# A change to a kernel

A Trainium2 kernel in raw Bass. Each change is traced through the code before it is run; then its result is given, and at the end why.

## The inputs

From the reference program:

~~~python
D_MODEL = 1024
BATCH = 1
SEQ = 512
DEPTH = 2
GRID_W = 64
CTX_LEN = 256
HA = 4
DA = 64
HB = 8
NOPE_B = 64
ROPE_B = 32
V_B = 64
Q_RANK = 256
KV_RANK = 128
HC = 8
KVC = 2
G_C = HC // KVC
DC = 64
WINDOW = 128
BRANCH_W = 512
N_BRANCH = 3
Q_BLOCK = 128
D_FF = 2816
CONV_W = 3
ROPE_BASE = 10000.0
EPS = 1e-6
NEG_INF = -1e30
N_MOD = 6
MLA_SCALE = (NOPE_B + ROPE_B) ** -0.5
IN_WIDTHS = (HA * 2 * DA, HA * 2 * DA, HA * 2 * DA, Q_RANK, KV_RANK, ROPE_B, HC * DC, KVC * DC, KVC * DC)
IN_SPLITS = tuple(int(v) for v in np.cumsum(IN_WIDTHS)[:-1])
N_IN = int(sum(IN_WIDTHS))
MIX_WIDTH = D_MODEL
SSD_HEADS = 8
SSD_HEAD_DIM = 64
SSD_INNER = SSD_HEADS * SSD_HEAD_DIM
SSD_GROUPS = 2
SSD_STATE = 128
SSD_CONV = 4
SSD_CHUNK = 256
SSD_XBC = SSD_INNER + 2 * SSD_GROUPS * SSD_STATE
SC_HEADS = 4
SC_HEAD_DIM = 64
SC_WIDTH = SC_HEADS * SC_HEAD_DIM
SC_CONV = 3
NSA_HEADS = 4
NSA_HEAD_DIM = 64
NSA_WIDTH = NSA_HEADS * NSA_HEAD_DIM
NSA_KV = NSA_HEAD_DIM
CMP_BLOCK = 32
NEG = -1e30
def setup_inputs(seed=0):
    out = dict(first_inputs(seed))
    for name, value in second_inputs(seed + 1).items():
        if name != "x":
            out[name + "_2"] = value
    return out
def setup_inputs(seed=0):
    import zlib
    import numpy as np
    out = dict(_drawn_inputs(seed))
    spreads = {}
    factors = {'g_norm1': 8.0,
     'lam': 5.02,
     'g_diff': 8.0,
     'g_cq': 8.0,
     'g_ckv': 8.0,
     'sink': 8.0,
     'b_gate': 8.0,
     'g_norm2': 3.742,
     'conv_b': 3.916,
     'ssd_d_2': 5.028,
     'ssd_norm_w_2': 3.178,
     'cmp_k_pos_2': 64.0,
     'cmp_v_pos_2': 29.553,
     'ffn_norm_w_2': 3.112,
     'ffn_conv_b_2': 3.179,
     'final_norm_w_2': 8.738,
     'cmp_k_w1_2': 3.162,
     'cmp_k_w2_2': 3.18}
    for name, (base, spread) in spreads.items():
        noise = np.random.default_rng([zlib.crc32(name.encode()), seed]).standard_normal(out[name].shape)
        drawn = base * np.exp(spread * noise) if base else spread * noise
        out[name] = jnp.asarray(drawn.astype(out[name].dtype))
    for name, factor in factors.items():
        out[name] = (out[name] * factor).astype(out[name].dtype)
    return out
~~~

## The kernel

This version passes the check below. Parts that the changes do not touch are left out, as marked.

~~~python
from contextlib import ExitStack, nullcontext
import numpy as np
import concourse.bass as bass
from concourse import mybir
F32 = mybir.dt.float32
F32R = mybir.dt.float32r
ALU = mybir.AluOpType
ACT = mybir.ActivationFunctionType
AX = mybir.AxisListType
P = 128
D = 1024
KT = D // P
LAT, CTX = 512, 256
T = CTX + LAT
LATC, CTXC = (CTX, T), (0, CTX)
# ... lines 16 to 18 left out
FF_TILES = 22
# ... lines 20 to 27 left out
        self.sem, self.base = sem, 0
# ... lines 29 to 32 left out
def column(v):
    return np.ascontiguousarray(np.asarray(v).reshape(-1, P).T)
# ... lines 35 to 39 left out
ADA_WITH = {"diff": 48, "up": 10, "window": 22}
ADA_RING = 3
class Scope:
    def __init__(self, k, ctx):
        k.scopes += 1
        self.k, self.ctx, self.number = k, ctx, k.scopes
    def sbuf(self, name, *shape, dtype=F32):
        return self.ctx.enter_context(self.k.nc.sbuf_tensor(f"{name}_{self.number}", list(shape), dtype))
class Core:
    def __init__(self, nc, ctx, inp, out, sources, small_at, tables_at):
        self.nc, self.inp, self.out = nc, inp, out
        self.sources, self.small_at, self.tables_at = sources, small_at, tables_at
        self.next_panel = self.ahead = 0
        self.scopes = 0
        with_ctx = Scope(self, ctx)
        self.stream = with_ctx.sbuf("residual_stream", P, KT, T)
        self.ring = with_ctx.sbuf("weight_ring", P, RING, SLOT)
        self.probs = with_ctx.sbuf("probs", P, 4, T)
        self.small = with_ctx.sbuf("small_vectors", P, inp["small"].shape[1])
        self.basics = with_ctx.sbuf("ones_and_identity", P, 2, P)
        self.mods = with_ctx.sbuf("modulations", P, DEPTH, 48, 2)
        self.gains = with_ctx.sbuf("norm_gains", P, 2, KT, 2)
        self.scalars = with_ctx.sbuf("scalars", P, 64)
# ... lines 63 to 66 left out
        def signal(name):
            self.signals[name] = Signal(ctx.enter_context(nc.semaphore(name)))
            return self.signals[name]
# ... lines 70 to 96 left out
        self.output_ready = signal("output_ready")
        self.output_stored = signal("output_stored")
        self.gates_ready = signal("gates_ready")
        self.gate_product = signal("gate_product")
        self.vector_link = signal("vector_link")
        self.pool_link = signal("pool_link")
        self.matrix_ready = signal("matrix_ready")
        self.column_ready = signal("column_ready")
        self.decay_argument = signal("decay_argument")
        self.decay_ready = signal("decay_ready")
        self.weights_ready = signal("weights_ready")
        self.constants_loaded = signal("constants_loaded")
# ... lines 109 to 114 stand in the diff
        self.panel_landed = [ctx.enter_context(nc.semaphore(f"panel_landed_{s}")) for s in range(RING)]
    def table(self, name):
        if name in ("ones", "ident"):
            return self.basics[:, int(name == "ident"), :]
        at, width = self.tables_at[name]
        return self.tables[:, at:at + width]
    def vec(self, name):
        at, width = self.small_at[name]
        return self.small[:, at:at + width]
    def slot(self, n):
        return self.ring[:, n % RING, :]
    def landed(self, n):
# ... lines 127 to 144 left out
def prepare(k):
    nc = k.nc
    lams = k.probs[:, 1, 0:DEPTH * 4 * 64].rearrange("p (a b c) -> p a b c", a=DEPTH, b=4)
    with nc.Block() as block:
        @block.sync
        def _(sp):
# ... lines 151 to 154 left out
            sp.dma_start(k.stream[:, :, :], k.inp["tokens"]).then_inc(k.tokens_loaded.sem, 16)
# ... lines 156 to 160 left out
        def _(dve):
# ... lines 162 to 175 left out
            for l in range(DEPTH):
# ... lines 177 to 179 left out
                dve.tensor_scalar(k.scalars[:, 10 + l:11 + l], k.vec(f"g_diff{l}"), 1.0 - LAM_INIT[l], None,
                                  ALU.mult).then_inc(k.prep_vector.sem, 1)
                dve.tensor_scalar(k.scalars[:, 16 + 8 * l:24 + 8 * l], k.vec(f"sink{l}"), 8.0, None,
# ... lines 183 to 192 left out
def modulation_rows(k, dve, first, count):
    scratch = k.scratch.rearrange("p a b -> p (a b)")
    done = 0
    for n in range(first, first + count):
        l, tile = divmod(n, 48)
        dve.wait_ge(k.ada_landed[n % ADA_RING], 16 * (n // ADA_RING + 1))
        for s in range(2):
            if done >= 3:
                dve.wait_ge(*k.modulated(done - 2))
            at = D * (done % 3)
            dve.scalar_tensor_tensor(scratch[:, at:at + D], k.ada_slot(n), 1.0, k.cond[:, s, :], ALU.mult,
# ... lines 204 to 207 left out
    for l in range(DEPTH):
        a, b = max(first - 48 * l, 0), min(first + count - 48 * l, 48)
        if a < b:
            bias = k.vec(f"b_ada{l}")[:, a:b].unsqueeze(2).to_broadcast([P, b - a, 2])
            dve.tensor_tensor(k.mods[:, l, a:b, :], k.mods[:, l, a:b, :], bias, ALU.add).then_inc(
                k.modulated.sem, 1)
            done += 1
    return done
def load_modulations(k, pool, first, count):
    for n in range(count):
        pool.wait_ge(*k.modulated(2 * (n + 1)))
        k.load_ada(pool, first + n + ADA_RING)
def modulated_gains(k, dve, l, which):
    at = 8 + 24 * which
    gain = k.vec(f"g_norm{which + 1}{l}").unsqueeze(2).to_broadcast([P, KT, 2])
# ... lines 223 to 229 stand in the diff
    ranges_of = ranges if isinstance(ranges[0], list) else [ranges] * len(groups)
    before = [sum(len(ranges_of[h]) for h in range(g)) for g in range(len(groups) + 1)]
    tiles_before = [sum(len(ranges_of[h]) * len(groups[h]) for h in range(g)) for g in range(len(groups) + 1)]
    R = len(ranges_of[0])
# ... lines 234 to 240 stand in the diff
                sp.wait_ge(*k.modulated(2 * (ada - ADA_RING)))
                for n in range(RING):
                    k.load_panel(sp, n)
        @block.gpsimd
        def _(pool):
            if ada:
                load_modulations(k, pool, 0, ada)
            subtract_ahead(k, pool, ahead)
        @block.scalar
        def _(act):
            if ada:
                act.wait_ge(*k.tokens_loaded(16))
            n = 0
            for t in range(len(groups) + 1):
                for src, _, _, _ in () if summed or t == len(groups) else groups[t]:
# ... lines 256 to 264 left out
                if not summed:
                    act.wait_ge(*k.squares_summed(sum(len(group) for group in groups[:g + 1])))
# ... lines 267 to 272 left out
            split_ahead(k, act, ahead)
            for q, (g, i, (src, dst, gain, shift)) in enumerate(flat):
                if split:
                    act.wait_ge(*k.scaled_ready(q + 1))
                    if shifted:
                        rounded = act.activation(split[0][q], dst, ACT.Identity, bias=shift(ranges_of[0][0][2]))
                    else:
                        rounded = act.activation(split[0][q], dst, ACT.Copy)
                    rounded.then_inc(k.high_ready.sem, 1)
                elif shifted:
                    for s, (a, b, which) in enumerate(ranges_of[0]):
                        act.wait_ge(*k.scaled_ready(R * q + s + 1))
                        act.activation(dst[:, a:b], dst[:, a:b], ACT.Identity, bias=shift(which))
        @block.tensor
        def _(pe):
            n = 0
            for g, group in enumerate(() if summed else groups):
                if g >= 2:
                    pe.wait_ge(*k.deviation_ready(before[g - 1]))
                for i in range(len(group)):
                    pe.wait_ge(*k.squares_ready(n + 1))
                    for s, (a, b, _) in enumerate(ranges_of[g]):
                        last = pe.matmul(k.psum[:, sums(g, s), 0:b - a], k.table("ones"),
                                         k.probs[:, n % 2, a:b], start=(i == 0), stop=(i == len(group) - 1))
# ... lines 297 to 299 left out
        def _(dve):
            if ada:
                done = modulation_rows(k, dve, 0, ada)
# ... lines 303 to 306 left out
            for g, group in enumerate(groups):
# ... lines 308 to 312 left out
                dve.wait_ge(*k.inverse_ready(before[g + 1]))
                if modulation:
                    dve.wait_ge(*k.gains_ready(1))
                for src, dst, gain, _ in group:
                    for a, b, which in ranges_of[g]:
                        dve.scalar_tensor_tensor(dst[:, a:b], src[:, a:b], gain(which), k.probs[:, 3, a:b],
                                                 ALU.mult, ALU.mult).then_inc(k.scaled_ready.sem, 1)
            for q, (_, _, (_, dst, _, _)) in enumerate(flat if split else ()):
                dve.wait_ge(*k.high_ready(ahead + q + 1))
                high = split[0][q].bitcast(F32)
                if shifted:
                    rest = dve.scalar_tensor_tensor(split[1][q], dst, flat[q][2][3](ranges_of[0][0][2]), high,
# ... lines 325 to 342 stand in the diff
    k.next_ada += ada
    through = [max(q + 1 for q, job in enumerate(jobs) if job[0] == panel) for panel in range(count)]
    def bank(q):
        return k.psum[0:jobs[q][2], q % 8, 0:jobs[q][3]]
    with nc.Block() as block:
        @block.sync
        def _(sp):
            for panel in range(count):
                sp.wait_ge(*k.product_ready(through[panel]))
                k.load_panel(sp, n0 + panel + RING)
        @block.gpsimd
        def _(pool):
            load_modulations(k, pool, ada0, ada)
# ... lines 356 to 374 left out
        if ada:
            @block.vector
            def _(dve):
                k.summed = modulation_rows(k, dve, ada0, ada)
    k.ends(product_ready=len(jobs), product_stored=len(jobs), modulated=k.summed if ada else 0)
def triple(stationary, moving):
    return [(stationary[0], moving[0]), (stationary[0], moving[1]), (stationary[1], moving[0])]
def split_tiles(k, sources, highs, lows):
    with k.nc.Block() as block:
        @block.scalar
        def _(act):
            split_ahead(k, act, 1)
            for source, high in zip(sources, highs):
                act.activation(high, source, ACT.Copy).then_inc(k.high_ready.sem, 1)
# ... lines 389 to 392 left out
        def _(dve):
            for n, (source, high, low) in enumerate(zip(sources, highs, lows)):
                dve.wait_ge(*k.high_ready(n + 2))
                dve.tensor_tensor(low, source, high.bitcast(F32), ALU.subtract).then_inc(k.low_ready.sem, 1)
    k.ends(high_ready=len(sources), low_ready=len(sources))
def split_high(k, act, n0, panel, width, busy):
    act.wait_ge(*k.landed(n0 + panel))
    if busy is not None:
        act.wait_ge(*busy)
    act.activation(k.splits[0][:, (n0 + panel) % RING, 0:width], k.slot(n0 + panel)[:, 0:width],
                   ACT.Copy).then_inc(k.high_ready.sem, 1)
def split_low(k, dve, n0, r, width, ready):
    s = (n0 + r) % RING
    dve.wait_ge(*ready)
    dve.tensor_tensor(k.splits[1][:, s, 0:width], k.ring[:, s, 0:width],
                      k.splits[0][:, s, 0:width].bitcast(F32), ALU.subtract).then_inc(k.low_ready.sem, 1)
def split_ahead(k, act, count):
    for panel in range(count):
        split_high(k, act, k.next_panel, panel, KT * P, None)
    k.ahead = count
def subtract_ahead(k, pool, count):
    for panel in range(count):
        split_low(k, pool, k.next_panel, panel, KT * P, k.high_ready(panel + 1))
def take_ahead(k):
    ahead, k.ahead = k.ahead, 0
    return ahead
# ... lines 419 to 421 left out
def project_split(k, jobs, count, width):
    nc = k.nc
    n0 = k.stage_panel = k.take_panels(count)
    ahead = take_ahead(k)
# ... lines 426 to 432 left out
    with nc.Block() as block:
# ... lines 434 to 437 left out
        def _(sp):
            for panel in range(count):
                sp.wait_ge(*k.low_ready(panel + 1))
                k.load_panel(sp, n0 + panel + RING)
        @block.tensor
        def _(pe):
            at = -1
            for q, (panel, pairs, cols, _) in enumerate(jobs):
                if panel != at:
                    pe.wait_ge(*k.low_ready(panel + 1))
# ... lines 448 to 458 left out
        def _(act):
            if not ahead:
# ... lines 461 to 486 left out
        def _(dve):
            if not ahead:
                split_low(k, dve, n0, 0, width(0), k.high_ready(1))
            at, conv = -1, 0
            for q, (panel, _, _, store) in enumerate(jobs):
                if panel != at:
                    at = panel
                    if panel + 1 < count:
                        split_low(k, dve, n0, panel + 1, width(panel + 1), k.high_ready(panel + 2))
# ... lines 496 to 506 left out
    k.ends(product_ready=len(jobs), product_stored=len(jobs) - convs, high_ready=count, low_ready=count,
# ... lines 508 to 510 left out
def feature_jobs(panel, m0, width, moving, tiles, target, ranges, kt=KT, rows=P):
# ... lines 512 to 531 left out
def copy_tiles(k, pairs):
    act_pairs, dve_pairs, pool_pairs = pairs[0::3], pairs[1::3], pairs[2::3]
    with k.nc.Block() as block:
# ... lines 535 to 546 left out
def token_jobs(panel, at, width, cols, moving, target, tokens, kt=KT):
    return [(panel, lambda w, t=t: [
        (moving(c)[:, t * P:(t + 1) * P], w[:, c * width + at:c * width + at + cols]) for c in range(kt)],
        P, cols, copy_to(target(t)), kt) for t in tokens]
def rope(k, tiles):
# ... lines 552 to 554 left out
    with nc.Block() as block:
# ... lines 556 to 583 left out
def attention(k, units, scale, jobs=(), count=0):
# ... lines 585 to 611 left out
    with nc.Block() as block:
# ... lines 613 to 619 left out
        def _(pe):
            for t in range(U + lag + 1):
                if t < U:
                    for j, segments in enumerate(units[t]["maps"]):
# ... lines 624 to 626 left out
                        for (a, b), pairs in segments:
                            for i, (stationary, moving) in enumerate(pairs):
                                last = pe.matmul(scores(m, T)[:, a:b] if b <= T else None, stationary, moving,
# ... lines 630 to 662 left out
        def _(dve):
# ... lines 664 to 669 left out
            for t in range(U + lag + 1):
                if t < U:
                    for j in range(M):
                        m, unit = M * t + j, units[t]
                        dve.wait_ge(*k.scores_ready(m + 1))
                        for at, mask in unit["add"]:
                            view = scores(m, T)[:, at:at + mask.shape[1]]
                            link(dve.tensor_tensor(view, view, mask, ALU.add))
                        link(dve.tensor_reduce(maxima[m % 4], scores(m, unit["keys"]), AX.X, ALU.max))
                        if unit["sink"] is None:
# ... lines 680 to 685 left out
                if 0 <= u < U:
                    unit = units[u]
                    for j in range(M):
# ... lines 689 to 691 left out
                        if unit["sink"] is not None:
                            link(dve.tensor_tensor(sums[m % 4], sums[m % 4], sinks[m % 4], ALU.add))
                        if unit["keep"] is not None:
# ... lines 695 to 698 left out
                        if unit["gate"] is not None:
# ... lines 700 to 722 left out
        def _(act):
            for t in range(U + lag):
                if t < U:
                    for j in range(M):
# ... lines 727 to 730 left out
                        if unit["sink"] is not None:
# ... lines 732 to 749 left out
def merge(k, l, mixed, highs, lows, merged, context):
    nc, count = k.nc, 24
    n0 = k.take_panels(count)
    ahead = take_ahead(k)
    array = k.sources[n0][0]
    R = 2 if context else 1
    width, gate_width = 12 * P, KT * P
    bias = k.vec(f"b_gate{l}")
    regions = [(0, LATC)] + ([(1, CTXC)] if context else [])
    before = (-2, 0, 1, 3, 5, 6)
# ... lines 760 to 764 left out
    with nc.Block() as block:
# ... lines 766 to 776 left out
        def _(pe):
            with pe.Fori(0, count // 6) as i:
                for q in range(6):
                    branch = q % 3
                    pe.wait_ge(*k.low_ready(i * 6 + (q + 1)))
                    pe.wait_ge(*k.gate_product(i * (10 * R) + before[q] * R))
                    for region, (a, b) in regions:
                        gate, part = banks(q, region)
                        for c in range(KT):
                            for j, (w, x) in enumerate(triple(split_parts(k, n0, q, c * P),
                                                              (highs[:, c, a:b], lows[:, c, a:b]))):
                                pe.matmul(gate, w, x, start=(c + j == 0), stop=(c == KT - 1 and j == 2))
                        for c in range(4):
                            last = pe.matmul(part, k.slot(n0 + q)[:, (KT + c) * P:(KT + c + 1) * P],
# ... lines 791 to 793 left out
        def _(act):
            if not ahead:
                split_high(k, act, n0, 0, gate_width, None)
            for n in range(count):
# ... lines 798 to 800 left out
                for region, (a, b) in regions:
                    act.wait_ge(*k.product_ready(n * R + region + 1))
                    act.wait_ge(*k.gate_product(i * (10 * R) + before[q] * R))
                    act.activation(k.probs[:, q % 2, a:b], banks(q, region)[0], ACT.Sigmoid,
                                   bias=bias[:, q % 3 * KT + n // 3:q % 3 * KT + n // 3 + 1]).then_inc(
                                       k.gates_ready.sem, 1)
        @block.vector
        def _(dve):
            def body(i, final):
                step = 0
                for q in range(6):
                    if not (final and q == 5):
                        split_low(k, dve, n0, q + 1, gate_width, k.high_ready(i * 6 + (q + 2)))
                    target = merged[:, bass.ds(i * 2 + q // 3, 1), :].rearrange("p a b -> p (a b)")
                    for region, (a, b) in regions:
                        dve.wait_ge(*k.gates_ready(i * (6 * R) + (q * R + region + 1)))
                        part = banks(q, region)[1]
                        if q % 3 == 0:
                            dve.tensor_tensor(target[:, a:b], part, k.probs[:, q % 2, a:b],
# ... lines 820 to 823 left out
                        dve.tensor_tensor(k.probs[:, 2, a:b], part, k.probs[:, q % 2, a:b],
# ... lines 825 to 830 left out
            if not ahead:
                split_low(k, dve, n0, 0, gate_width, k.high_ready(1))
# ... lines 833 to 835 left out
    k.ends(product_ready=R * count, gates_ready=R * count, gate_product=R * 40, high_ready=count,
           low_ready=count)
def add_product(k, highs, lows, kt, halves, regions, scale, squares=False, block=None):
    nc, tiles = k.nc, KT
    count = tiles * halves
    n0 = k.take_panels(count)
    ahead = take_ahead(k)
# ... lines 843 to 853 left out
    going_on = block is not None
    with nullcontext(block) if going_on else nc.Block() as block:
        @block.sync
        def _(sp):
            with sp.Fori(0, total - 1) as i:
                for r in range(RING):
                    sp.wait_ge(*k.low_ready(i * RING + (r + 1)))
                    sp.dma_start(k.ring[:, (n0 + r) % RING, 0:width], array[i * RING + (r + RING)]).then_inc(
                        k.panel_landed[(n0 + r) % RING], 16)
            for j in range(count - RING, count):
                sp.wait_ge(*k.low_ready(j + 1))
                k.load_panel(sp, n0 + j + RING)
        @block.tensor
        def _(pe):
            def products(i, t):
                for half in range(halves):
                    p = t * halves + half
                    pe.wait_ge(*k.low_ready(i * panels_per_body + (p + 1)))
                    if going_on and half == 1:
                        pe.wait_ge(*k.roped(0))
                    for region, (_, (a, b), _) in enumerate(regions):
                        if half == 0:
                            pe.wait_ge(*k.product_stored(i * (2 * R) + (t - 2) * R + region + 1))
                        for c in range(per):
                            tile = half * per + c
                            for j, (w, x) in enumerate(triple(split_parts(k, n0, p, c * P),
                                                              (highs[:, tile, a:b], lows[:, tile, a:b]))):
# ... lines 881 to 883 left out
            if going_on:
# ... lines 885 to 905 left out
        def _(act):
            squared = 0
            def square():
# ... lines 909 to 912 left out
                act.activation(squared_tiles[:, squared % 2 if squared else 2, 0:n], k.stream[:, squared, first:end],
                               ACT.Square).then_inc(k.squares_ready.sem, 1)
                squared += 1
            for m in range(count):
                if m >= ahead:
                    split_high(k, act, n0, m, width, k.product_ready(m - 1) if m >= 2 or going_on else None)
# ... lines 919 to 923 left out
        def _(dve):
            def body(i, final):
                for r in range(body_tiles):
                    for half in range(halves):
                        p = r * halves + half
                        if not (final and p == panels_per_body - 1):
                            split_low(k, dve, n0, p + 1, width, k.high_ready(i * panels_per_body + (p + 2)))
                    target = k.stream[:, bass.ds(i * 2 + r, 1), :].rearrange("p a b -> p (a b)")
                    for region, ((a, b), _, which) in enumerate(regions):
                        dve.wait_ge(*k.product_ready(i * panels_per_body + (r + 1) * halves))
                        factor = 1.0
                        if scale is not None:
                            factor = scale[:, bass.ds(i * 2 + r, 1), which:which + 1].rearrange(
# ... lines 937 to 939 left out
            if not ahead:
                split_low(k, dve, n0, 0, width, k.high_ready(1))
# ... lines 942 to 944 left out
    k.ends(product_ready=count, product_stored=R * tiles, high_ready=count, low_ready=count,
           squares_ready=tiles if squares else 0, squares_added=tiles - 2 if squares else 0)
def ffn_up(k, block, highs, lows, hidden_highs, hidden_lows, n, weights, biases, causal):
    nc, count = k.nc, 2 * FF_TILES
# ... lines 949 to 951 left out
    width = KT * P
    next_width = FF_TILES // 2 * P
    centre, others = (2, ((1, 1), (0, 2))) if causal else (1, ((0, 1), (2, -1)))
    def sums(r, half):
        return k.psum[:, 2 * r + half, 0:n]
    def buffer(r, half):
        return k.probs[:, 2 * r + half, 0:n]
    @block.sync
    def _(sp):
        with sp.Fori(0, count // 2 - 1) as i:
            for r in range(2):
                sp.wait_ge(*k.low_ready(i * 2 + (r + 1)))
                sp.dma_start(k.ring[:, (n0 + r) % RING, 0:width], array[i * 2 + (r + 2)]).then_inc(
                    k.panel_landed[(n0 + r) % RING], 16)
        for j in (count - 2, count - 1):
            sp.wait_ge(*k.low_ready(j + 1))
            k.load_panel(sp, n0 + j + RING)
    @block.tensor
    def _(pe):
        with pe.Fori(0, FF_TILES // 2) as i:
            for r in range(2):
                for half in range(2):
                    pe.wait_ge(*k.low_ready(i * 4 + (2 * r + half + 1)))
# ... lines 975 to 980 stand in the diff
                                             stop=(c == KT - 1 and j == 2))
                    last.then_inc(k.product_ready.sem, 1)
    @block.scalar
    def _(act):
        def high_hidden(f):
            act.wait_ge(*k.hidden_ready(f + 1))
            act.activation(hidden_highs[:, f, :], buffer(f % 2, 0), ACT.Copy).then_inc(k.shifted_ready.sem, 1)
        for f in range(FF_TILES):
            r = f % 2
            for half in range(2):
                act.wait_ge(*k.product_ready(2 * f + half + 1))
                if 2 * f + half + 2 < count:
                    split_high(k, act, n0, 2 * f + half + 2, width, k.product_ready(2 * f + half + 1))
                elif half == 0:
                    split_high(k, act, n0, count, next_width, None)
                    k.ahead = 1
                act.wait_ge(*k.roped(f - 1))
                at = half * FF_TILES + f
                act.activation(buffer(r, half), sums(r, half), ACT.Identity, bias=biases[:, at:at + 1],
# ... lines 1000 to 1004 left out
        high_hidden(FF_TILES - 1)
    @block.vector
    def _(dve):
        def low_hidden(f, r):
            dve.wait_ge(*k.shifted_ready(f + 1))
            high = hidden_highs[:, bass.ds(f, 1), :].rearrange("p a b -> p (a b)")
            low = hidden_lows[:, bass.ds(f, 1), :].rearrange("p a b -> p (a b)")
            dve.tensor_tensor(low, buffer(r, 0), high.bitcast(F32), ALU.subtract).then_inc(k.roped.sem, 1)
        def tile(f, r, last):
            if not last:
                for half in range(2):
                    split_low(k, dve, n0, half, width, k.high_ready(f * 2 + (half + 3)))
            else:
                split_low(k, dve, n0, count, next_width, k.high_ready(count + 1))
            dve.wait_ge(*k.centre_ready(f * 2 + 2))
            for o, (tap, shift) in enumerate(others):
                if o:
                    dve.wait_ge(*k.taps_added(f * 4 + 2))
                for half in range(2):
                    s = sums(r, half)
                    if shift > 0:
                        target, source = buffer(r, half)[:, shift:n], s[:, 0:n - shift]
                    else:
                        target, source = buffer(r, half)[:, 0:n + shift], s[:, -shift:n]
                    scalar = weights[:, tap, :][:, bass.ds(f + half * FF_TILES, 1)]
                    dve.scalar_tensor_tensor(target, source, scalar, target, ALU.mult,
                                             ALU.add).then_inc(k.taps_added.sem, 1)
            dve.wait_ge(*k.gated_ready(f + 1))
            dve.tensor_tensor(buffer(r, 0), buffer(r, 0), buffer(r, 1), ALU.mult).then_inc(
                k.hidden_ready.sem, 1)
        tile(0, 0, False)
        with dve.Fori(0, FF_TILES // 2 - 1) as i:
            tile(i * 2 + 1, 1, False)
            low_hidden(i * 2, 0)
            tile(i * 2 + 2, 0, False)
            low_hidden(i * 2 + 1, 1)
        tile(FF_TILES - 1, 1, True)
        low_hidden(FF_TILES - 2, 0)
        low_hidden(FF_TILES - 1, 1)
    k.ends(product_ready=count, high_ready=count, low_ready=count, centre_ready=2 * FF_TILES,
           taps_added=4 * FF_TILES, gated_ready=FF_TILES, hidden_ready=FF_TILES, shifted_ready=FF_TILES,
           roped=FF_TILES)
def feed_forward(k, columns, stream, normalise, conv, scale, causal, squares):
    a, b = columns
    n = b - a
    with ExitStack() as ctx:
# ... lines 1051 to 1063 stand in the diff
    k.splits = [scope.sbuf(f"split_{part}", P, RING, SPLIT_SLOT, dtype=F32R) for part in ("high", "low")]
def unit(maps, keys, values, out, row, add=(), keep=None, sink=None, gate=None, subtract=None,
         accumulate=False):
    return dict(maps=maps, keys=keys, values=values, out=out, row=row, add=add, keep=keep, sink=sink,
                gate=gate, subtract=subtract, accumulate=accumulate)
def segments(keys, parts):
    return [((a, min(a + BANK, keys)), [(q, kk(a, min(a + BANK, keys))) for q, kk in parts])
            for a in range(0, keys, BANK)]
def first_model_layer(k, l):
    context = l < DEPTH - 1
    ranges = [(*LATC, 0), (*CTXC, 1)]
    with ExitStack() as outer:
        scope = Scope(k, outer)
        mixed = scope.sbuf("mixed", P, 12, T)
        normed = scope.sbuf("normed", P, KT, T)
        with ExitStack() as inner:
            mix_branches(k, l, Scope(k, inner), mixed, normed, context)
        with ExitStack() as inner:
            scope = Scope(k, inner)
            take_split_ring(k, scope)
            highs, lows = (scope.sbuf(f"normed_{part}", P, KT, T, dtype=F32R) for part in ("high", "low"))
            a, b = (0, T) if context else LATC
            def split(source):
                split_tiles(k, *([t[:, c, a:b] for c in range(KT)] for t in (source, highs, lows)))
            split(normed)
            merge(k, l, mixed, highs, lows, normed, context)
            split(normed)
            add_product(k, highs, lows, KT, 1, [(LATC, LATC, 0)] + ([(CTXC, CTXC, 1)] if context else []),
                        k.mods[:, l, 16:24, :], squares=True)
    conv = k.vec(f"conv_w{l}").rearrange("p (a b) -> p a b", a=3), k.vec(f"conv_b{l}")
# ... lines 1094 to 1101 stand in the diff
    cols = [LATC, CTXC]
    query_cols = cols if context else [LATC]
    normed = lambda c: normed_tiles[:, c, :]
    tiles = scope.sbuf("queries_and_keys", P, 16, T)
    values = scope.sbuf("values", P, 6, 512)
    k.turned = scope.sbuf("probs_turned", P, 2, T)
    k.tables = scope.sbuf("tables", P, k.inp["tables"].shape[1])
    ada = ADA_WITH if l == 0 else dict.fromkeys(ADA_WITH, 0)
    if l == 0:
        k.ada_ring = scope.sbuf("modulation_ring", P, ADA_RING, KT * P)
        k.cond = mixed[:, 8:11, :].rearrange("p a b -> p (a b)")[:, 0:2 * D].rearrange("p (a b) -> p a b", a=2)
        k.scratch = tiles
        prepare(k)
    q_tiles = [(CTX + P * i, 0, T) for i in range(4)] + ([(P * i, 0, CTX) for i in range(2)] if context else [])
    stream_norm(k, l, 0, normed_tiles, ranges, ada=ADA_FIRST if l == 0 else 0)
# ... lines 1117 to 1120 left out
    for j in range(2):
        jobs += feature_jobs(j, 0, 256, normed, 2, lambda m, j=j: q[:, 2 * j + m, :], query_cols)
    for j in range(2):
        jobs += feature_jobs(2 + j, 0, 256, normed, 2, lambda m, j=j: kk[:, 2 * j + m, :], cols)
    for j in range(2):
        jobs += token_jobs(4 + j, 0, 256, 256, normed, lambda t, j=j: values[:, t, 256 * j:256 * j + 256], range(6))
    project(k, jobs, 6, ada["diff"])
    rope(k, [(q[:, c, :], "64") for c in range(4)] + [(kk[:, c, :], "64") for c in range(4)])
    latent_q, latent_kv, kr, qr = mixed[:, 4:6, :], mixed[:, 6, :], mixed[:, 7, :], k.turned
    jobs = feature_jobs(0, 0, 256, normed, 2, lambda m: latent_q[:, m, :], query_cols)
    jobs += feature_jobs(1, 0, 256, normed, 2, lambda m: mixed[:, 6 + m, :], cols)
# ... lines 1132 to 1140 left out
    gain = k.scalars[:, 10 + l:11 + l]
    queried = ranges if context else ranges[:1]
    norm(k, [[(mixed[:, h, :], mixed[:, h, :], lambda s: gain, None)] for h in range(4)]
         + [[(latent_q[:, c, :], latent_q[:, c, :], lambda s, c=c: k.vec(f"g_cq{l}")[:, c:c + 1], None)
             for c in range(2)], [(latent_kv, latent_kv, lambda s: k.vec(f"g_ckv{l}"), None)]],
# ... lines 1146 to 1151 left out
    project(k, jobs, 2, ada["up"])
    rope(k, [(qr[:, 0, :], "32"), (qr[:, 1, :], "32"), (kr, "32")])
    queried = slice(0 if context else CTX, T)
# ... lines 1155 to 1166 left out
    for j in range(2):
        jobs += feature_jobs(j, 0, 256, normed, 2, lambda m, j=j: q[:, 2 * j + m, :], query_cols)
    jobs += feature_jobs(2, 0, 256, normed, 1, lambda m: kk, cols)
    jobs += token_jobs(2, P, 256, P, normed, lambda t: values[:, t, 0:P], range(6))
    project(k, jobs, 3, ada["window"])
# ... lines 1172 to 1202 left out
def short_convolution(k, b_tiles, c_tiles, h_tiles, weights, targets):
    with k.nc.Block() as block:
# ... lines 1205 to 1223 left out
def step_sizes(k, l, token_major, gates, rows, columns):
    r0, r1, r2, r3, r4, r5 = rows
    with k.nc.Block() as block:
# ... lines 1227 to 1255 left out
        def _(act):
            act.activation(k.scalars[0:8, 13:14], k.vec(f"a_log{l}")[0:8, :], ACT.Exp).then_inc(
                k.decay_ready.sem, 1)
            act.wait_ge(*k.matrix_ready(1))
            act.activation(r0, k.psum[0:8, 1, 0:LAT], ACT.Identity, bias=k.vec(f"dt_bias{l}")[0:8, :]).then_inc(
# ... lines 1261 to 1266 left out
            act.activation(columns, k.psum[:, 0, 0:64], ACT.Copy).then_inc(k.decay_ready.sem, 1)
# ... lines 1268 to 1281 left out
def state_space(k, l, x, b_tiles, c_tiles, z, xdt, cb, cumulated, columns, targets):
# ... lines 1283 to 1287 left out
    with nc.Block() as block:
# ... lines 1289 to 1345 left out
        def _(dve):
            for t in range(TILES):
                dve.wait_ge(*k.swapped_ready(t + 1))
                dt = columns[:, 16 * t:16 * t + 8].unsqueeze(2).to_broadcast([P, 8, 64])
# ... lines 1350 to 1352 left out
            for n in range(N + 1):
                h, j = divmod(n, TILES)
                if n < N:
# ... lines 1356 to 1358 left out
                    dve.tensor_scalar(k.probs[:, n % 4, j * P:LAT], k.psum[:, h % 2, j * P:LAT],
                                      columns[:, 16 * j + 8 + h:16 * j + 9 + h], 0.0, ALU.subtract,
                                      ALU.min).then_inc(k.decay_argument.sem, 1)
            for m in range(4):
                dve.wait_ge(*k.output_ready(TILES * 2 * (m + 1)))
                dve.scalar_tensor_tensor(targets[:, m, :], x[:, m, :], k.vec(f"ssd_d{l}")[:, m:m + 1],
# ... lines 1365 to 1371 left out
def compress(k, l, source, gathered, hid_rows, hid, keys, values):
# ... lines 1373 to 1376 left out
    with nc.Block() as block:
# ... lines 1378 to 1383 left out
        def _(dve):
# ... lines 1385 to 1387 left out
            for part in range(2):
                rows = slice(64 * part, 64 * part + 64)
                for half in range(2):
                    pos = k.vec(f"cmp_pos{l}")[rows, 16 * half:16 * half + 16].unsqueeze(1).to_broadcast([64, B, 16])
                    dve.tensor_tensor(gathered[rows, 32 * part:32 * part + B, 16 * half:16 * half + 16],
                                      strips[rows, half:half + B, :], pos, ALU.add).then_inc(k.column_ready.sem, 1)
# ... lines 1394 to 1404 left out
            pe.transpose(k.psum[:, 1, 0:64], hid_rows, k.table("ident")[0:64, 0:64]).then_inc(k.swapped_ready.sem, 1)
            pe.wait_ge(*k.turned_copied(1))
            pe.matmul(k.psum[:, 2, 0:B], w2[:, 0:P], hid[:, 0:B], start=True, stop=True)
            pe.matmul(k.psum[0:B, 3, 0:64], hid[:, 32:32 + B], w2[:, P:P + 64], start=True, stop=True).then_inc(
                k.matrix_ready.sem, 1)
        @block.scalar
        def _(act):
            act.wait_ge(*k.product_ready(4))
            act.activation(hid_rows, k.psum[0:64, 0, 0:P], ACT.Gelu_apprx_tanh).then_inc(k.gated_ready.sem, 1)
            act.wait_ge(*k.swapped_ready(1))
            act.activation(hid, k.psum[:, 1, 0:64], ACT.Copy).then_inc(k.turned_copied.sem, 1)
            act.wait_ge(*k.matrix_ready(1))
# ... lines 1417 to 1426 stand in the diff
        def _(sp):
            sp.dma_start(k.tables[:, :], k.inp[name]).then_inc(k.constants_loaded.sem, 16)
    k.ends(constants_loaded=16)
def second_model_layer(k, l):
    with ExitStack() as ctx:
        scope = Scope(k, ctx)
        tile = scope.sbuf("branch_tiles", P, 35, LAT)
        take_split_ring(k, scope)
        highs, lows = (scope.sbuf(f"normed_{part}", P, KT, LAT, dtype=F32R) for part in ("high", "low"))
        k.turned = scope.sbuf("probs_turned", P, 2, T)
        k.tables = scope.sbuf("tables", P, k.inp["tables_2"].shape[1])
        load_constants(k, "tables_2")
        parts = [highs[:, c, :] for c in range(KT)], [lows[:, c, :] for c in range(KT)]
        plain_norm(k, k.vec(f"attn_norm{l}"), tile[:, 8:16, :], parts, summed=l > 0, ahead=1)
        second_branches(k, l, tile, highs, lows)
# ... lines 1442 to 1448 stand in the diff
    def tile_job(panel, target, store=None):
        pairs = lambda p: [(split_parts(k, k.stage_panel, p, c * P), (highs[:, c, :], lows[:, c, :]))
                           for c in range(KT)]
        if store is None or not isinstance(store, tuple):
            function = store or ACT.Copy
            return (panel, pairs, LAT, lambda act, sums: act.activation(target, sums, function))
        return (panel, pairs, LAT, (target,) + store)
    def token_job(panel, t, width, target):
        pairs = lambda p: [((highs[:, c, t * P:(t + 1) * P], lows[:, c, t * P:(t + 1) * P]),
                            split_parts(k, k.stage_panel, p, c * width, width)) for c in range(KT)]
        return (panel, pairs, width, copy_to(target))
    project_split(k, [tile_job(m, tile[:, 24 + m, :]) for m in range(6)], 6, lambda panel: KT * P)
    short_convolution(k, [tile[:, 24 + m, :] for m in range(2)], [tile[:, 26 + m, :] for m in range(2)],
                      [tile[:, 28 + m, :] for m in range(2)],
                      k.vec(f"sc_conv{l}").rearrange("p (a b) -> p a b", a=3), [mixed[:, 4 + m, :] for m in range(2)])
    conv_w = k.vec(f"ssd_conv_w{l}").rearrange("p (a b) -> p a b", a=4)
    jobs = []
    for m, place in enumerate((12, 13, 14, 15, 8, 9, 10, 11)):
        jobs.append(tile_job(m, tile[:, place, :], (lambda tap, m=m: conv_w[:, tap, m:m + 1],
                                                    k.vec(f"ssd_conv_b{l}")[:, m:m + 1])))
# ... lines 1469 to 1471 left out
    project_split(k, jobs, 13, lambda panel: KT * (P if panel < 12 else 20))
    gates = tile[:, 33, 128:176]
    columns = tile[:, 34, 0:64]
    rows = [tile[0:8, j, :] for j in (24, 25, 26, 32, 27, 28)]
    step_sizes(k, l, token_major, gates, rows, columns)
    state_space(k, l, tile[:, 12:16, :], tile[:, 8:10, :], tile[:, 10:12, :], tile[:, 16:20, :],
                tile[:, 20:24, :], tile[:, 24:32, :], rows[3], columns, mixed[:, 0:4, :])
    norm(k, [[(mixed[:, c, :], mixed[:, c, :], lambda s, c=c: k.vec(f"ssd_norm{l}")[:, c:c + 1], None)
# ... lines 1480 to 1484 left out
    project_split(k, jobs, 6, lambda panel: KT * P)
# ... lines 1486 to 1507 left out
def store_result(k):
    with k.nc.Block() as block:
        @block.sync
        def _(sp):
            sp.dma_start(k.out.rearrange("(c p) t -> p c t", p=P), k.stream[:, :, CTX:T]).then_inc(
                k.result_stored.sem, 16)
            sp.wait_ge(*k.result_stored(16))
def build(nc, inp, out, sources, small_at, tables_at, tables_at_2, stop=None):
    with ExitStack() as ctx:
        k = Core(nc, ctx, inp, out, sources, small_at, tables_at)
        k.rope_columns = (CTX, T)
# ... lines 1519 to 1521 left out
        plain_norm(k, k.vec("g_final"), k.stream[:, :, CTX:T])
# ... lines 1523 to 1525 left out
        plain_norm(k, k.vec("final_norm"), k.stream[:, :, CTX:T])
        store_result(k)
def swap_matrix(dim):
    m = np.zeros((P, P), np.float32)
    for f in range(P):
        at, half = f % dim, dim // 2
        if at < half:
            m[f + half, f] = -1.0
        else:
            m[f - half, f] = 1.0
    return m
def rotation(angles, dim):
    index = np.arange(P) % (dim // 2)
    return np.cos(angles).T[index].astype(np.float32), np.sin(angles).T[index].astype(np.float32)
def axial_angles(dim):
    n = dim // 4
    inv = np.float32(10000.0) ** (-np.arange(n, dtype=np.float32) / np.float32(n))
    rows = np.repeat(np.arange(LAT // 64, dtype=np.float32), 64)
    cols = np.tile(np.arange(64, dtype=np.float32), LAT // 64)
# ... lines 1545 to 1561 left out
def second_tables(weights):
    i, j = np.arange(P)[:, None], np.arange(P)[None, :]
    inv = (np.float32(1.0) / np.float32(10000.0) ** (np.arange(32, dtype=np.float32) / np.float32(32)))
    cos, sin = rotation((np.arange(LAT, dtype=np.float32)[:, None] * inv[None, :]).astype(np.float32), 64)
# ... lines 1566 to 1574 left out
def padded_halves(w):
    out = np.zeros(w.shape[:-1] + (2, FF_TILES * P), w.dtype)
    out[..., 0:w.shape[-1] // 2] = w.reshape(w.shape[:-1] + (2, -1))
    return out
def up_panels(w):
    w = w.reshape(w.shape[0], 2, FF_TILES, P).transpose(0, 2, 1, 3)
# ... lines 1581 to 1585 left out
def lay_out(a):
# ... lines 1587 to 1590 left out
    for l in range(DEPTH):
        arrays[f"ada_{l}"] = np.ascontiguousarray(a["w_ada"][l].T).reshape(48, P, D)
# ... lines 1593 to 1598 left out
        query = w[:, 1952:2464].reshape(D, 2, 4, 64).transpose(0, 2, 1, 3).reshape(D, 512)
# ... lines 1600 to 1608 left out
        branch[2] = branch[2].reshape(2, 4, 64, D).transpose(1, 0, 2, 3).reshape(512, D)
        gate = a["w_gate"][l].reshape(KT, P, 3, KT, P).transpose(3, 2, 1, 0, 4).reshape(24, P, KT * P)
        part = branch.reshape(3, 4, P, KT, P).transpose(3, 0, 2, 1, 4).reshape(24, P, 4 * P)
        add(f"merge_{l}", np.concatenate([gate, part], axis=2))
# ... lines 1613 to 1619 left out
    for l in range(DEPTH):
        b = {name[:-2]: np.asarray(a[name][l]) for name in a if name.endswith("_2") and name != "final_norm_w_2"}
        for name, key in (("attn_norm", "attn_norm_w"), ("ffn_norm", "ffn_norm_w"), ("ssd_conv_b", "ssd_conv_b"),
# ... lines 1623 to 1631 left out
        small.append((f"cmp_pos{l}", np.concatenate([b["cmp_k_pos"].T, b["cmp_v_pos"].T], axis=0)))
# ... lines 1633 to 1646 left out
        down = np.zeros((FF_TILES * P, D), np.float32)
# ... lines 1648 to 1655 left out
    arrays["cond"] = np.ascontiguousarray(np.broadcast_to(np.stack([a["c"][0], a["c_ctx"]]), (P, 2, D)))
    arrays["lam"] = np.ascontiguousarray(np.broadcast_to(a["lam"], (P,) + a["lam"].shape))
    tokens = np.concatenate([a["ctx"][0], a["x"][0]], axis=0)
    arrays["tokens"] = np.ascontiguousarray(tokens.T.reshape(KT, P, T).transpose(1, 0, 2))
    return arrays, order, small_at, tables_at, tables_at_2
def kernel(**inputs):
# ... lines 1662 to 1668 left out
    out = nc.dram_tensor("out_0", (D, LAT), F32, kind="ExternalOutput").ap()
# ... lines 1670 to 1672 left out
    return np.ascontiguousarray(got.results[0]["out_0"].T)[None]
~~~

## The check

Each version is built for the chip and then run in the instruction-level simulator with its race detector on. The run must end, and the outputs must be finite and agree with the reference within bounds. A version can fail by a data race, a semaphore race, a deadlock, NaN or inf, wrong values, a read of memory that it has not written, or a refusal by the build. The simulator fills memory that was never written with NaN and refuses most reads of bytes that still belong to an earlier tile.

## Change 1, to the kernel above

~~~diff
--- before.py
+++ after.py
@@ -109,6 +109,7 @@
         self.high_ready = signal("high_ready")
         self.low_ready = signal("low_ready")
         self.gains_ready = signal("gains_ready")
+        self.normed_ready = signal("normed_ready")
         self.tokens_loaded = signal("tokens_loaded")
         self.modulated = signal("modulated")
         self.ada_landed = [ctx.enter_context(nc.semaphore(f"modulation_panel_landed_{s}")) for s in range(ADA_RING)]
@@ -223,7 +224,7 @@
     dve.scalar_tensor_tensor(k.gains[:, which, :, :], k.mods[:, l, at:at + 8, :], 1.0, gain,
                              ALU.add, ALU.mult).then_inc(k.gains_ready.sem, 1)
 def norm(k, groups, dim, ranges, split=None, modulation=None, ada=0, summed=False,
-         ahead=0):
+         ahead=0, block=None):
     nc = k.nc
     flat = [(g, i, tile) for g, group in enumerate(groups) for i, tile in enumerate(group)]
     dims = dim if isinstance(dim, list) else [dim] * len(groups)
@@ -234,7 +235,9 @@
     shifted = flat[0][2][3] is not None
     def sums(g, s):
         return SQUARES_BANK if summed else 4 * (g % 2) + s
-    with nc.Block() as block:
+    going_on = block is not None
+    tile_ready = k.normed_ready if going_on else k.low_ready
+    with nullcontext(block) if going_on else nc.Block() as block:
         if ada:
             @block.sync
             def _(sp):
@@ -325,18 +328,20 @@
                                                     ALU.add, ALU.subtract)
                 else:
                     rest = dve.tensor_tensor(split[1][q], dst, high, ALU.subtract)
-                rest.then_inc(k.low_ready.sem, 1)
+                rest.then_inc(tile_ready.sem, 1)
     squares = 0 if summed else len(flat)
     k.ends(squares_ready=squares, squares_summed=squares, deviation_ready=before[-1],
            inverse_ready=before[-1], scaled_ready=tiles_before[-1],
-           high_ready=len(flat) if split else 0, low_ready=len(flat) if split else 0,
+           high_ready=len(flat) if split else 0, low_ready=len(flat) if split and not going_on else 0,
+           normed_ready=len(flat) if going_on else 0,
            gains_ready=1 if modulation else 0)
-def stream_norm(k, l, which, target, ranges, split=None, columns=(0, T), ada=0, summed=False, ahead=0):
+def stream_norm(k, l, which, target, ranges, split=None, columns=(0, T), ada=0, summed=False, ahead=0,
+                block=None):
     a, b = columns
     group = [(k.stream[:, c, a:b], target[:, c, :],
               lambda s, c=c: k.gains[:, which, c, s:s + 1],
               lambda s, c=c: k.mods[:, l, 24 * which + c, s:s + 1]) for c in range(KT)]
-    norm(k, [group], D, ranges, split, (l, which), ada, summed, ahead)
+    norm(k, [group], D, ranges, split, (l, which), ada, summed, ahead, block)
 def project(k, jobs, count, ada=0):
     nc = k.nc
     n0, ada0 = k.take_panels(count), k.next_ada
@@ -975,6 +980,8 @@
                     if half == 0:
                         pe.wait_ge(*k.taps_added(i * 8 + 4 * (r - 1)))
                     for c in range(KT):
+                        if r + half == 0:
+                            pe.wait_ge(*k.normed_ready(c + 1 - KT))
                         for j, (w, x) in enumerate(triple(split_parts(k, n0, half, c * P),
                                                           (highs[:, c, :], lows[:, c, :]))):
                             last = pe.matmul(sums(r, half), w, x, start=(c + j == 0),
@@ -1051,13 +1058,13 @@
         scope = Scope(k, ctx)
         take_split_ring(k, scope)
         highs, lows = (scope.sbuf(f"normed_{part}", P, KT, n, dtype=F32R) for part in ("high", "low"))
-        with ExitStack() as inner:
-            target = Scope(k, inner).sbuf("normed", P, KT, n)
-            normalise(target, [highs[:, c, :] for c in range(KT)], [lows[:, c, :] for c in range(KT)])
-        with ExitStack() as inner:
-            scope = Scope(k, inner)
-            hidden = [scope.sbuf(f"hidden_{part}", P, FF_TILES, n, dtype=F32R) for part in ("high", "low")]
-            with k.nc.Block() as block:
+        with k.nc.Block() as block:
+            with ExitStack() as inner:
+                target = Scope(k, inner).sbuf("normed", P, KT, n)
+                normalise(target, [highs[:, c, :] for c in range(KT)], [lows[:, c, :] for c in range(KT)], block)
+            with ExitStack() as inner:
+                scope = Scope(k, inner)
+                hidden = [scope.sbuf(f"hidden_{part}", P, FF_TILES, n, dtype=F32R) for part in ("high", "low")]
                 ffn_up(k, block, highs, lows, *hidden, n, *conv, causal)
                 add_product(k, *hidden, FF_TILES, 2, [((a, b), (0, n), stream)], scale, squares, block)
 def take_split_ring(k, scope):
@@ -1094,8 +1101,8 @@
     for stream, columns in enumerate((LATC, CTXC) if context else (LATC,)):
         n = columns[1] - columns[0]
         feed_forward(k, columns, stream,
-                     lambda target, highs, lows: stream_norm(k, l, 1, target, [(0, n, stream)], (highs, lows), columns,
-                                                             summed=stream == 0, ahead=2),
+                     lambda target, highs, lows, block: stream_norm(k, l, 1, target, [(0, n, stream)], (highs, lows), columns,
+                                                             summed=stream == 0, ahead=2, block=block),
                      conv, k.mods[:, l, 40:48, :], causal=False, squares=not context)
 def mix_branches(k, l, scope, mixed, normed_tiles, context):
     ranges = [(*LATC, 0), (*CTXC, 1)]
@@ -1417,10 +1424,10 @@
             act.activation(keys, k.psum[:, 2, 0:B], ACT.Copy)
             act.activation(values, k.psum[0:B, 3, 0:64], ACT.Copy)
     k.ends(product_ready=4, column_ready=5, gated_ready=1, swapped_ready=1, turned_copied=1, matrix_ready=1)
-def plain_norm(k, gain, target, split=None, summed=True, ahead=0):
+def plain_norm(k, gain, target, split=None, summed=True, ahead=0, block=None):
     norm(k, [[(k.stream[:, c, CTX:T], target[:, c, :], lambda s, c=c: gain[:, c:c + 1], None)
               for c in range(KT)]], D, [(0, LAT, 0)], split,
-         summed=summed, ahead=ahead)
+         summed=summed, ahead=ahead, block=block)
 def load_constants(k, name):
     with k.nc.Block() as block:
         @block.sync
@@ -1442,7 +1449,8 @@
         split_tiles(k, [tile[:, c, :] for c in range(KT)], *parts)
         add_product(k, highs, lows, KT, 1, [(LATC, (0, LAT), 0)], None, squares=True)
     conv = k.vec(f"ffn_conv_w{l}").rearrange("p (a b) -> p a b", a=3), k.vec(f"ffn_conv_b{l}")
-    feed_forward(k, LATC, 0, lambda target, highs, lows: plain_norm(k, k.vec(f"ffn_norm{l}"), target, (highs, lows), ahead=2),
+    feed_forward(k, LATC, 0, lambda target, highs, lows, block: plain_norm(k, k.vec(f"ffn_norm{l}"), target, (highs, lows), ahead=2,
+                                                                 block=block),
                  conv, None, causal=True, squares=True)
 def second_branches(k, l, tile, highs, lows):
     mixed = tile[:, 0:8, :]
~~~

### Trace

1. The diff, hunk by hunk.
 - Core: a new semaphore `normed_ready`.
 - `norm`: a `block` argument. With a block given it opens no Block of its own, and its eight low-part subtractions increment `normed_ready` instead of `low_ready`. `k.ends` moves with that.
 - `stream_norm` and `plain_norm`: pass `block` through.
 - `ffn_up`, tensor engine: for `r + half == 0`, a wait `normed_ready(c + 1 - KT)` before each c.
 - `feed_forward`: one Block now holds norm, `ffn_up` and `add_product`. The "normed" buffer is released and "hidden_high/low" are allocated inside it.
 - Both callers' lambdas pass the block, with `ahead=2` unchanged.

2. What the removed boundary carried. Before, norm's Block closed before `ffn_up` opened, so every engine's norm work preceded every engine's up-projection work. Five queues now run on: ACT (2 panel splits, 8 tile roundings), DVE (scale and subtract), Pool (`subtract_ahead`, 2 panels), PE (square sums when not summed), and SP, which is idle in norm and can start `ffn_up` at once.

3. Numbers for `normed_ready`. KT is 8. On first use the base is 0 and norm's `k.ends` adds 8, so the waits are 8 + c + 1 - 8 = 1..8. DVE increments once per tile q after `split[1][q]` is written, and before that it waits `high_ready(ahead + q + 1)` for the ACT rounding. So PE at c reads `highs[:, c]` and `lows[:, c]` after both writes, and c = 7 waits for 8. Later Fori trips repeat values already reached. The lambda argument count matches the new four-argument call.

4. Numbers for `high_ready`. With base H, ACT makes H+1, H+2 for panels 0 and 1, then H+3..H+10 for tiles. `ends` adds 8. In `ffn_up`, DVE's first wait is `high_ready(0 * 2 + 0 + 3)` = H+11, which is the split of panel 2, the 11th ACT increment. Only ACT increments it here, so the count resolves. Pool's `high_ready(panel + 1)` was formed before `ends`, giving H+1 and H+2.

5. Does "hidden" overwrite "normed" while it is still being read? ACT's first write of `hidden_highs` waits `hidden_ready(1)`, which DVE gives after gated and tap work that itself needs products 1 and 2. PE gave those only after `normed_ready` 8, the last DVE read of normed. DVE's `hidden_lows` writes wait `shifted_ready`, an ACT increment later than ACT's rounding reads. Closed by `k.normed_ready(c + 1 - KT)` plus those two waits.

6. probs and PSUM. Norm's last use of `k.probs[:, 3]` is the DVE scaling. `ffn_up`'s ACT writes `buffer(0, 0)` = probs 0 after `product_ready(1)`, again behind tile 8. PE writes `sums(0, 0)` = bank 0. Norm for the context stream sums squares in bank 0 (g = 0, s = 0), and DVE's scaling waits `inverse_ready`, so the first product, behind `normed_ready(1)`, follows the read that produced the inverse. The exact ACT and DVE lines there are left out. The value of SQUARES_BANK is left out too.

7. Numbers for `low_ready`, base L, now not moved by norm. Who increments?
 - Pool: `split_low(k, pool, ..., k.high_ready(panel + 1))`, panels 0 and 1, intended values L+1 and L+2.
 - DVE: in `tile(0, 0, False)`, `split_low(k, dve, n0, half, ...)` for panels 2 and 3, intended values L+3 and L+4.
 Moving the tile increments to `normed_ready` took eight DVE increments away from the count, but two different engines still count on it inside one Block.

8. Can DVE's panel 2 increment come before Pool's panel 1 increment? What DVE's needs:
 - `high_ready(3)`, given by ACT's split of panel 2.
 - ACT's split waits `product_ready(1)` and `landed(n0 + 2)`.
 - `product_ready(1)` comes from PE after `low_ready(1)` and `normed_ready` 1..8.
 - The load of panel 2 is issued by SP after `low_ready(1)`; the literals `i * 2 + (r + 2)` and `% RING` show a ring of two.
 - `normed_ready` comes from DVE, fed by ACT.
 Every item needs only Pool's first increment. No printed line on ACT, DVE, PE or SP waits for Pool's second before this point.

9. Follow that interleaving. Pool has finished panel 0 (L+1) and is inside panel 1. PE finishes product 1, SP has loaded panel 2 into slot n0 % 2, ACT rounds it, and DVE subtracts and increments: `low_ready` = L+2. Two waits for L+2 are outstanding:
 - PE, r = 0, half = 1: `pe.wait_ge(*k.low_ready(i * 4 + (2 * r + half + 1)))` = L+2, then it reads `splits[1]` of panel 1's slot, which Pool is still writing.
 - SP, r = 1: `sp.wait_ge(*k.low_ready(i * 2 + (r + 1)))` = L+2, then it overwrites `k.ring` of that slot with panel 3 while Pool still reads it.
 Either wait can be met by Pool's increment for panel 1 or by DVE's for panel 2. The Trainium skill's architecture overview states that engines are independent and synchronise only through semaphores, so no queue order joins Pool and DVE.

10. Is there an indirect closure? Pool runs on `high_ready(2)`, early in norm, so on ordinary timing it is finished long before product 1. That is a likelihood of durations, not an order. The old Block end supplied the order, and the new wait on `normed_ready` names only DVE's increments. In `split_tiles` Pool and DVE may also mix on `low_ready`, but its Block ends before any wait on that count.

11. Remaining places. From `ffn_up` into `add_product` the ahead panel is subtracted by DVE (`split_low(k, dve, n0, count, ...)`), so `low_ready` there has one incrementer. `gains_ready` is made and waited for in norm by DVE. Space is unchanged: the same buffers live at the same times. Defining several functions per engine in one Block already happens with `ffn_up` and `add_product`.

12. Weighing. The new tile handoff and the memory reuse are ordered. Pool's second increment of `low_ready` is not ordered with DVE's next ones, while PE and SP wait for L+2. This arises at the first feed-forward and at each one after. The values computed would probably be right on the simulated timing, so failure depends on the detector treating unordered increments as a race. The first failure would be an ambiguous wait on `low_ready`, with the slot accesses of step 9 as its consequence. The forecast is a semaphore race.

Verdict before the run: it fails with a semaphore race (chance of passing: 33 in 100).

### Result

The version failed with a semaphore race.

~~~text
SemaphoreRace: DVE (I-8432) increments semaphore 140:low_ready from 50 to 51 and is not ordered after SP (I-26465)'s wait for it >= 50, which can be met by Pool (I-7852) (incremented it to 50) and also by this update: on hardware the wait may pass after either.
~~~

## Why change 1 failed

Another version passed the same check. Against the failing version:

~~~diff
--- before.py
+++ after.py
@@ -1039,6 +1039,7 @@
             dve.wait_ge(*k.gated_ready(f + 1))
             dve.tensor_tensor(buffer(r, 0), buffer(r, 0), buffer(r, 1), ALU.mult).then_inc(
                 k.hidden_ready.sem, 1)
+        dve.wait_ge(*k.low_ready(2))
         tile(0, 0, False)
         with dve.Fori(0, FF_TILES // 2 - 1) as i:
             tile(i * 2 + 1, 1, False)
~~~

In one Block two engines now count on `low_ready`: Pool in `subtract_ahead` (ahead panels 0 and 1) and DVE in `tile(0, 0, False)` (panels 2 and 3). The message has Pool raising it to 50 and DVE to 51, so the base is 48. SP's `sp.wait_ge(*k.low_ready(i * 2 + (r + 1)))` with i = 0, r = 1 asks for 50.

DVE's panel 2 increment needs `high_ready`, `product_ready(1)`, the panel 2 load and the eight tiles. All of these need only Pool's first increment. DVE could therefore supply the 50 before Pool has finished panel 1. In the passing kernel the end of norm's Block ordered Pool first.

The rule, from the message, is that a wait must not be satisfiable by another, unordered increment. The added `dve.wait_ge(*k.low_ready(2))` places DVE's increments after Pool's second, so 50 can only mean panel 1 is subtracted. That is a cure.

A chip could be harmed: the architecture page says engines synchronise only through semaphores. If Pool lagged, SP would overwrite a ring slot Pool still reads, and PE could read an unfinished low part. That order of events is not run, and it is unlikely on usual timing.

The trace in hindsight. The forecast was right, and for the real cause. Steps 8 and 9 decided it: every condition for DVE's panel 2 increment needs only Pool's first, while SP waits for L+2. With L = 48 this is the message's 50, and DVE's 51 is L+3 in the simulated order.

The message names the SP wait. The PE wait for the same value, `i * 4 + (2 * r + half + 1)` = 2, has the same ambiguity by the code but is not named.

The result settles step 12's doubt whether the detector objects although Pool finished first. Step 8's ring of two is inferred from literals, because RING's line is left out. Step 6's bank and `inverse_ready` reading rested partly on left-out lines; the passing version keeps that code.

To carry over. When two phases are merged into one Block, list for each semaphore every engine that increments it in either phase. Where two engines share a count and a wait in that Block asks for only part of it, find the wait or barrier that orders the later engine's first increment after the earlier engine's last, or after the waits that count the earlier engine's increments.
